# A change to a kernel

A Trainium2 kernel in raw Bass. Each change is traced through the code before it is run; then its result is given, and at the end why.

## The inputs

From the reference program:

~~~python
D_MODEL = 1024
BATCH = 1
SEQ = 1024
DEPTH = 1
D_MIX = D_MODEL
M_HEADS = 4
M_DH = 96
M_W = M_HEADS * M_DH
M_CHUNK = 64
M_CONV = 4
A_HEADS = 6
A_KV = 2
A_DH = 64
A_W = A_HEADS * A_DH
A_KVW = A_KV * A_DH
WINDOW = 128
S_HEADS = 4
S_DH = 64
S_W = S_HEADS * S_DH
S_BLOCK = 128
EPS = 1e-6
SPLITS = (M_W, M_W, M_HEADS, M_HEADS, M_W,
          A_W, A_KVW, A_KVW, A_W,
          S_W, S_W, S_W, S_W)
N_IN = int(sum(SPLITS))
OFFSETS = tuple(int(o) for o in np.cumsum(SPLITS)[:-1])
DEPTH_2 = 2
N_EVEN = (DEPTH_2 + 1) // 2
N_ODD = DEPTH_2 // 2
NSA_HEADS = 8
HEAD_DIM = 64
KV_GROUPS = 2
HEADS_PER_GROUP = NSA_HEADS // KV_GROUPS
N_BRANCH = 3
CMP_BLOCK = 32
CMP_STRIDE = 16
CMP_HIDDEN = 128
SEL_BLOCK = 64
SEL_TOPK = 8
WINDOW_2 = 512
Q_BLOCK = 128
FORCE_BONUS = 1e4
NEG = -1e30
POOL_WIDTH = D_MODEL // 2
POOL_WINDOWS = (2, 4, 8, 16)
POOL_GROUPS = len(POOL_WINDOWS)
POOL_GROUP_DIM = POOL_WIDTH // POOL_GROUPS
NSA_WIDTH = NSA_HEADS * HEAD_DIM
CONV_WIDTH = 31
def setup_inputs(seed=0):
    out = dict(first_inputs(seed))
    for name, value in second_inputs(seed + 1).items():
        if name != "x":
            out[name + "_2"] = value
    return out
def setup_inputs(seed=0):
    import zlib
    import numpy as np
    out = dict(_drawn_inputs(seed))
    spreads = {}
    factors = {'g_post': 2.948,
     'm_conv_b': 6.396,
     'm_b_i': 64.0,
     'm_norm_g': 4.623,
     'm_skip': 7.615,
     'a_sinks': 43.937,
     'cmp_pos_k_2': 29.645,
     'conv_b_pw1_2': 6.078,
     'conv_b_dw_2': 3.332,
     'conv_ln_b_2': 6.388,
     'conv_b_pw2_2': 3.951,
     'cmp_pos_v_2': 3.131}
    for name, (base, spread) in spreads.items():
        noise = np.random.default_rng([zlib.crc32(name.encode()), seed]).standard_normal(out[name].shape)
        drawn = base * np.exp(spread * noise) if base else spread * noise
        out[name] = __import__('jax').numpy.asarray(drawn.astype(out[name].dtype))
    for name, factor in factors.items():
        out[name] = (out[name] * factor).astype(out[name].dtype)
    return out
~~~

## The kernel

This version passes the check below. Parts that the changes do not touch are left out, as marked.

~~~python
import concourse.bass as bass
from concourse import mybir
from contextlib import ExitStack
F32 = mybir.dt.float32
F32R = mybir.dt.float32r
ALU = mybir.AluOpType
ACT = mybir.ActivationFunctionType
AX = mybir.AxisListType
P = 128
S = 1024
D = 1024
KC = D // P
TB = S // P
EPS = 1e-6
LN_EPS = 1e-5
NEG = -1e30
BIGF = 3e38
M_H, M_D, M_CONV = 4, 96, 4
M_W = M_H * M_D
A_H, A_D, A_W, A_KVW = 6, 64, 384, 128
S_H, S_D, S_W = 4, 64, 256
C_MU, C_MVG, C_MZ = 0, M_W, 2 * M_W + 2 * M_H
C_AQ = C_MZ + M_W
C_AK = C_AQ + A_W
C_AZ = C_AK + 2 * A_KVW
C_SQ = C_AZ + A_W
C_SK, C_SV, C_SZ = C_SQ + S_W, C_SQ + 2 * S_W, C_SQ + 3 * S_W
VGW = M_W + 2 * M_H
N_H, N_G, N_D = 8, 2, 64
N_CMP = 63
FF = 2816
FC = FF // P
CONV_W = 31
HALF = (1024 + CONV_W - 1) // 2
N_EVEN, N_ODD = 16, 15
GC = 256
G_N = FF // GC
G_T = 3 * G_N
SLOT = KC * VGW
(V_C, V_BMOD, V_GPRE, V_GPOST, V_MIX, V_FFN, V_BPW1, V_BDW, V_LNG, V_LNB, V_BPW2) = (
    0, 8, 32, 40, 48, 64, 80, 96, 104, 112, 120)
V_WDW, V_FINAL = 128, 376
V_CW, V_CB, V_NG, V_SKIP, V_PS = 384, 400, 404, 408, 412
V_POS = 416
N_COLS = 448
# ... lines 46 to 49 left out
def build(nc, x, c, w_mod, b_mod, g_pre, g_post, w_in, m_conv_w, m_conv_b, m_wq, m_wk, m_b_i, m_b_f,
# ... lines 51 to 55 left out
    with ExitStack() as ctx:
        base = (nc.sbuf_base + 31) // 32 * 32
        ARENA = 212480
        ctx.enter_context(nc.sbuf_tensor("arena", [P, ARENA // 4], F32))
        def place(name, shape, offset, dtype=F32):
            size = 4
            for n in shape[1:]:
                size *= n
            assert offset + size <= ARENA, name
            return nc.alloc_sbuf_tensor_at(name, shape, dtype, offset=base + offset)
        def sem(name):
            return ctx.enter_context(nc.semaphore(name))
        A_RING = 4 * KC * S
        A_SC = A_RING + 4 * 2 * SLOT
        A_SMALL = A_SC + 4 * 4 * S
        A_MAIN = A_SMALL + 4352
        A_BIG = A_MAIN + 4 * KC * S
        A_DISTS = A_BIG + 4 * FC * S
        xt = place("xt", [P, KC, S], 0)
        qt = place("qt", [P, N_H, S], 0, F32R)
        ring = place("ring", [P, 2, SLOT], A_RING)
        sc = place("sc", [P, 4, S], A_SC)
        cols = place("cols", [P, N_COLS], A_SMALL)
        ident = place("ident", [P, P], A_SMALL + 1792)
        ones = place("ones", [P, P], A_SMALL + 2304)
        stat = place("stat", [P, 16, 4], A_SMALL + 2816)
        misc = place("misc", [P, 288], A_SMALL + 3072)
        ht = place("ht", [P, KC, S], A_MAIN)
# ... lines 84 to 93 left out
        PASSES = ((0, 0), (1, 0), (0, 1))
# ... lines 95 to 97 left out
        ps = ctx.enter_context(nc.psum_tensor("ps", [P, 4096], F32))
        def bank(b, n=1):
            return ps[:, 512 * b:512 * (b + n)]
        def part(a, shape=None, parts=P):
            n = 1
            for s_ in shape:
                n *= s_
            v = big[0:parts, a:a + n]
            if len(shape) == 2:
                return v.rearrange("p (a b) -> p a b", a=shape[0])
            if len(shape) == 3:
                return v.rearrange("p (a b c) -> p a b c", a=shape[0], b=shape[1])
            return v
# ... lines 111 to 146 left out
        hid = part(21024, (2, N_CMP + 1))
        hbias = part(21152, (2,))
        cdist = part(21156, (TB, N_CMP))
        force = part(21664, (TB, 16))
        imp = part(21792, (16 * 6,))
        psum_p = part(21888, (2, 68))
        pw_rc = part(22024, (16,))
        den = part(22040, (4, 4))
        flat_ht = ht[:, :, :].rearrange("p a b -> p (a b)")
        crow = flat_ht[:, 2112:2624].rearrange("p (g n) -> p g n", g=2)
        oacc = flat_ht[:, 2624:3648].rearrange("p (i n) -> p i n", i=2)
        pt = sc[:, 2:4, :].rearrange("p a b -> p (a b)")
        w2k, w2v = misc[:, 64:192], misc[:, 192:256]
        zp = part(0, (KC, 2, HALF))
        zc = part(8432, (KC, S))
        tap_tiles = sc[:, 0:2, :].rearrange("p a b -> p (a b)")[:, 0:2 * CONV_W * 32].rearrange(
            "p (c t n) -> p c t n", c=2, t=CONV_W)
        stacked = sc[:, 2, 0:32]
        quarter_sums = [part(17648 + 512 * i, (512,)) for i in range(7)] + [sc[:, 2, 512:1024]]
        sg = part(16624, (S,))
        later = part(21616, (HALF - 1,))
        sum_taps = part(22144, (N_EVEN, KC))
        s = Signals()
        s.w_used = sem("w_used")
        s.par_in = sem("par_in")
        s.x_in = sem("x_in")
        s.small_in = sem("small_in")
        s.const_ok = sem("const_ok")
        s.stage_end = sem("stage_end")
        s.tr_done = sem("tr_done")
        s.tr_free = sem("tr_free")
        s.cols_ok = sem("cols_ok")
        s.c_act = sem("c_act")
        s.mod_done = sem("mod_done")
        s.sq_ready = sem("sq_ready")
        s.sq_used = sem("sq_used")
        s.rs_ready = sem("rs_ready")
        s.sum_done = sem("sum_done")
        s.h_mul = sem("h_mul")
        s.h_hi = sem("h_hi")
        s.h_ok = sem("h_ok")
        s.x_add = sem("x_add")
        s.w_hi = sem("w_hi")
        s.w_split = sem("w_split")
        s.act_hi = sem("act_hi")
        s.act_ready = sem("act_ready")
        s.pad_ok = sem("pad_ok")
        s.diag_ok = sem("diag_ok")
        s.conv_out = sem("conv_out")
        s.zc_ok = sem("zc_ok")
# ... lines 197 to 275 left out
        T_IN = len(tiles)
        tiles += [6, 2, 1, 1, 2, 1, 1, 1, 1]
        T_QK = len(tiles)
        tiles += [2]
        T_OUT = len(tiles)
        tiles += [2] * 4
        T_NIN = len(tiles)
        NIN_TILES = "kv_c w1 q q w1 k v u u".split()
        tiles += [{"kv_c": 1, "w1": 1, "q": 4, "k": 2, "v": 2, "u": 1}[kind] for kind in NIN_TILES]
        T_POOL = len(tiles)
        tiles += [1]
        T_MIX = len(tiles)
        tiles += [1] * 4
        T_F = []
# ... lines 290 to 296 left out
        def freed(t):
            split_before = sum(max(0, min(G_T, t - 1 - t0)) for t0 in T_F)
            if any(t0 <= t - 2 < t0 + G_T for t0 in T_F):
                return s.w_split, split_before
            return s.w_used, t - 1 - split_before
        def slot(t, parts=P):
            return ring[0:parts, t % 2, :]
        def tile_of(t, k, n):
            return slot(t)[:, 0:k * n].rearrange("p (k n) -> p k n", k=k)
        win_v = w_in[0].rearrange("(k p) n -> p k n", p=P)
        nin_v = nsa_w_in_2[0].rearrange("(k p) n -> p k n", p=P)
        STAGES = ("loaded attention_in attended mlstm_in mlstm_rows mlstm_qk mlstm_scanned mlstm_out "
                  "y_1 x_1 mixer_in mixer_attended mixer_turned x_2 x_3 convolved conv_normed x_4 x_5").split()
        def stage(eng, name):
            eng.drain().then_inc(s.stage_end, 1)
            eng.wait_ge(s.stage_end, 4 * (STAGES.index(name) + 1))
        J_IN = 0
        J_IN2 = J_IN + 3 + 3 + 3 + 2 + 4 + 2
        J_OUT = J_IN2 + 4 + 4 + 4
        J_NIN = J_OUT + 8
        J_MIX = J_NIN + 2 + 4 + 2 + 4 + 4
        J_PW2 = J_MIX + 8
        def a_slope(h):
            return 2.0 ** (-8.0 * (h + 1) / A_H)
        def n_slope(h):
            return 2.0 ** (-(h + 1))
        def unit(kind, i, h, q, k, w, v, dist=None, slope=1.0, gate=None, g=0, first=True, last=True):
            un = Unit()
            un.kind, un.i, un.h, un.q, un.k, un.w, un.v = kind, i, h, q, k, w, v
            un.dist, un.slope, un.gate, un.g = dist, slope, gate, g
            un.block = ("swa", "stick").index(kind) * TB + i if kind in ("swa", "stick") else 2 * TB + i
            un.first, un.last = first, last
            return un
        def rows_of(half):
            return slice(64 * half, 64 * half + 64)
# ... lines 332 to 381 left out
        N_NSA = len(nsa_units)
        N_SWA = len(swa_units)
        N_FIRST = N_SWA + len(stick_units)
        LAG, LAG_STICK = 2, 3
        N_PAR = 21
        N_F, N_PW = (0, FC + KC), FC
        N_A = (0, FC)
        N_DOWN = (8, 8 + 8 * G_N)
        LAST = 1 + 3 * (G_N - 1) + 1
        PE_CONV = (KC - 2, KC - 1)
        H_MUL = {0: 0, 3: 8, 5: 16, 6: 24}
        H_OK = {0: 0, 2: 8, 3: 16, 4: 24, 5: 32, 6: 40, 7: 48}
        def weights_row(n):
            return first_rows[:, n % 4, :]
        def block_end(units, i):
            return i == len(units) - 1 or units[i + 1].i != units[i].i
        x_kept = nc.dram_tensor("x_kept", [P, KC, S], F32)[:, :, :]
        block = ctx.enter_context(nc.Block())
        @block.sync
        def _(sp):
            def load(dst, src, arrived):
                sp.dma_start(dst, src).then_inc(arrived, 16)
            for half in range(2):
                load(big[:, 4096 * half:4096 * half + 4096].rearrange("p (t d) -> p t d", d=D),
                     x[0].rearrange("(t p) d -> p t d", p=P)[:, 4 * half:4 * half + 4, :], s.x_in)
            def rows(v, n, w=P):
                return v.rearrange("(a b) -> a b", b=w)
# ... lines 409 to 439 left out
            def tile(t, *pairs):
                if t >= 2:
                    sp.wait_ge(*freed(t))
                for dst, src in pairs:
                    load(dst, src, w_ready[t % 2])
            def joined(t, src, pieces):
                w, at, pairs = tile_of(t, KC, sum(n for _, n in pieces)), 0, []
                for c0, n in pieces:
                    pairs.append((w[:, :, at:at + n], src[:, :, c0:c0 + n]))
                    at += n
                tile(t, *pairs)
# ... lines 451 to 537 left out
        def _(pe):
            mm = pe.matmul
            def need(t):
                pe.wait_ge(w_ready[t % 2], arrives[t])
            def group(j):
                if j >= 2:
                    pe.wait_ge(g_free[j % 2], j // 2)
                return bank(2 * (j % 2), 2)
            def feature_chunk(j, w, kk, src, m, norm=None):
                o = group(j)
                for half in range(2):
                    for k in range(kk):
                        if norm is not None and half == 0:
                            pe.wait_ge(s.h_ok, H_OK[norm] + k + 1)
                        last = mm(o[0:m, 512 * half:512 * half + 512], w(k), src(k)[:, 512 * half:512 * half + 512],
                                  start=k == 0, stop=k == kk - 1)
                last.then_inc(s.g_out, 1)
            def used():
                pe.drain().then_inc(s.w_used, 1)
            pe.wait_ge(s.const_ok, 2)
            pe.wait_ge(s.par_in, 16 * N_PAR)
            for i, (n, o) in enumerate(((128, 0), (128, 128), (128, 256), (32, V_CW), (32, V_POS))):
                last = pe.transpose(ps[:, o:o + n], sc[0:n, 0, P * i:P * i + P], ident[0:n, 0:n])
            last.then_inc(s.tr_done, 1)
            pe.wait_ge(s.x_in, 32)
            for k in range(KC):
                b = 2 + 2 * (k % 2)
                if k >= 2:
                    pe.wait_ge(s.tr_free, k - 1)
                for t in range(TB):
                    last = pe.transpose(ps[:, 512 * b + P * t:512 * b + P * t + P],
                                        big[:, D * t + P * k:D * t + P * k + P], ident[:, :])
                last.then_inc(s.tr_done, 1)
            def norm_sum(n):
                pe.wait_ge(s.sq_used, 8 * n + 8)
                for half in range(2):
                    last = mm(bank(6 + half), ones[:, :], sc[:, 2, 512 * half:512 * half + 512], start=True, stop=True)
                last.then_inc(s.sum_done, 1)
            norm_sum(0)
            pe.wait_ge(s.w_used, KC)
            for n in range(24):
                last = mm(ps[:, 512 + n:513 + n], mod_sum[:, P * n:P * n + P], ones[:, 0:1], start=True, stop=True)
            last.then_inc(s.mod_done, 1)
            stage(pe, "loaded")
            hs = lambda k: ht[:, k, :]
            j = [J_IN]
            def wide(t, n, c0, m, count, norm=None):
                w = tile_of(t, KC, n)
                for i in range(count):
                    feature_chunk(j[0], lambda k: w[:, k, c0 + m * i:c0 + m * i + m], KC, hs, m,
                                  norm if i == 0 else None)
                    j[0] += 1
            def tokens(t, n, c0, m, per, stride):
                w = tile_of(t, KC, n)
                for i in range(TB // per):
                    o = group(j[0])
                    for b in range(per):
                        for k in range(KC):
                            last = mm(o[:, stride * b:stride * b + m], ht[:, k, P * (per * i + b):P * (per * i + b) + P],
                                      w[:, k, c0:c0 + m], start=k == 0, stop=k == KC - 1)
                    last.then_inc(s.g_out, 1)
                    j[0] += 1
# ... lines 600 to 606 left out
            def attention(units, n0, lag):
                N = len(units)
# ... lines 609 to 747 left out
            def compressed_tokens(kv):
                for g in range(2):
                    pe.wait_ge(s.cmp_hid, 2 * kv + g + 1)
                    if kv:
                        pe.wait_ge(s.cmp_copied, g + 1)
                    o = (3584, 3136)[g]
                    if kv == 0:
                        last = mm(ps[:, o:o + N_CMP], w2k, hid[:, g, 0:N_CMP], start=True, stop=True)
                    else:
                        last = mm(ps[0:N_CMP, o:o + 64], hid[:, g, 0:N_CMP], w2v, start=True, stop=True)
                    last.then_inc(s.cmp_h2, 1)
# ... lines 759 to 822 left out
            def n_heads(i):
                t = nsa_turn[i]
                pe.wait_ge(s.o_made, i + 1)
                pe.wait_ge(s.n_copied, t - 1)
                for c_ in range(4):
                    last = pe.transpose(ps[:, 2048 + 512 * (t % 2) + P * c_:2048 + 512 * (t % 2) + P * c_ + P],
                                        oacc[:, i % 2, P * c_:P * c_ + P], ident[:, :])
                last.then_inc(s.n_turned, 1)
# ... lines 831 to 853 left out
            def product(t0, j0, norm=None, src=hs):
                for i in range(4):
                    t = t0 + i
                    need(t)
                    w = tile_of(t, KC, 256)
                    for m in range(2):
                        feature_chunk(j0 + 2 * i + m, lambda k: w[:, k, P * m:P * m + P], KC, src, P,
                                      norm if i + m == 0 else None)
                    used()
# ... lines 863 to 880 left out
            def split_mm(o, part_, w, rows, start, stop):
                return mm(o, w, rows, start=start and part_ == 0, stop=stop and part_ == 2)
# ... lines 883 to 922 left out
            def ffn(l, norm):
                gates_and_ups(l, 0, 0, norm)
                with nc.tensor.Fori(0, (G_N - 1) // 2) as i:
                    for r in range(2):
                        gates_and_ups(l, i, 1 + r)
                        downs(l, i, r, True)
                downs(l, 0, G_N - 1, False)
# ... lines 930 to 937 left out
            def tap_sums(c_, parity):
                n = PE_CONV[c_]
                for t in range(CONV_W):
                    plane, m = (t + parity) % 2, (t + parity) // 2
                    for i in range(4):
                        rows = slice(32 * i, 32 * i + 32)
                        j_ = t % 4
                        last = mm(bank(4 * parity + i)[32 * j_:32 * j_ + 32, :], tap_tiles[rows, c_, t, :],
                                  zp[rows, n, plane, m:m + 512], start=t < 4, stop=t >= CONV_W - 4)
                last.then_inc(s.conv_out, 1)
            def fold(c_, parity):
                pe.wait_ge(s.conv_taken, 2 * c_ + parity + 1)
                for i in range(4):
                    last = mm(bank(4 * parity)[32 * i:32 * i + 32, :], stacked, quarter_sums[4 * parity + i],
                              start=True, stop=True)
                last.then_inc(s.fold_out, 1)
# ... lines 954 to 966 left out
            for k in range(KC):
                if k in PE_CONV:
                    pe.wait_ge(s.zc_ok_pe, 2 * PE_CONV.index(k) + 2)
                else:
                    pe.wait_ge(s.zc_ok, k + 1)
                for half in range(2):
                    last = mm(bank(2 + half), ones[:, :], zc[:, k, 512 * half:512 * half + 512],
                              start=k == 0, stop=k == KC - 1)
            last.then_inc(s.mean_done, 1)
            stage(pe, "convolved")
            for k in range(KC):
                pe.wait_ge(s.sq_ready, 8 * 5 + k + 1)
                for half in range(2):
                    last = mm(bank(6 + half), ones[:, :], sc[:, k % 2, 512 * half:512 * half + 512],
                              start=k == 0, stop=k == KC - 1)
                last.then_inc(s.sq_used, 1)
            stage(pe, "conv_normed")
            product(T_PW2, J_PW2, norm=5)
            norm_sum(6)
            stage(pe, "x_4")
            ffn(1, 6)
            norm_sum(7)
            stage(pe, "x_5")
            pe.wait_ge(s.h_ok, H_OK[7] + 8)
            for t in range(TB):
                if t >= 2:
                    pe.wait_ge(s.out_ready, t - 1)
                for k in range(KC):
                    last = pe.transpose(ps[:, 1024 * (t % 2) + P * k:1024 * (t % 2) + P * k + P],
                                        ht[:, k, P * t:P * t + P], ident[:, :])
                last.then_inc(s.ft_done, 1)
        @block.scalar
        def _(a):
            f = a.activation
            chained = [0]
            def chain(ins):
                chained[0] += 1
                ins.then_inc(s.act_chain, 1)
                a.wait_ge(s.act_chain, chained[0])
            a.wait_ge(s.cols_ok, 1)
            f(misc[:, 8:16], cols[:, V_C:V_C + 8], ACT.Silu).then_inc(s.c_act, 1)
            def square(n, k, src):
                if 8 * n + k >= 2:
                    a.wait_ge(s.sq_used, 8 * n + k - 1)
                f(sc[:, k % 2, :], src[:, k, :], ACT.Square).then_inc(s.sq_ready, 1)
            def root(n, eps=EPS):
                if n == 5:
                    a.wait_ge(s.sq_used, 8 * n + 8)
                else:
                    a.wait_ge(s.sum_done, n + 1 - (n > 5))
                f(sc[:, 3, :], bank(6, 2), ACT.Sqrt, bias=eps, scale=1.0 / D).then_inc(s.rs_ready, 1)
            for k in range(KC):
                a.wait_ge(s.tr_free, k + 1)
                if k == 0:
                    a.wait_ge(s.tr_done, 1)
                square(0, k, xt)
            root(0)
            stage(a, "loaded")
            for k in range(KC):
                a.wait_ge(s.h_mul, k + 1)
                f(ht[:, k, :], ht[:, k, :], ACT.Identity, bias=misc[:, 16 + k:17 + k]).then_inc(s.h_ok, 1)
            def copy_out(j, jobs):
                for outs, m, per, stride, pieces, funcs, scale in jobs:
                    a.wait_ge(s.g_out, j + 1)
                    src = bank(2 * (j % 2), 2)[0:m, :]
# ... lines 1032 to 1053 left out
            def copy_pt(n, un):
                a.wait_ge(s.pt_done, n + 1)
                if n >= 2:
                    a.wait_ge(s.pv_done, n - 1)
                e = min(P, un.w)
                blocks = (un.w + P - 1) // P
                f(sc[0:e, 2 + n % 2, 0:P * blocks], ps[0:e, 2048:2048 + P * blocks], ACT.Copy).then_inc(s.pt_copied, 1)
            def soft_attention(units, n0):
                N = len(units)
                for i in range(N + LAG):
                    if i < N:
                        un, n = units[i], n0 + i
                        a.wait_ge(s.l_done, n + 1)
                        r = stat[:, n % 16, :]
                        row = weights_row(n)[:, 0:un.w]
                        f(r[:, 3:4], misc[:, 2 + un.h:3 + un.h], ACT.Exp, bias=r[:, 0:1])
                        f(row, row, ACT.Exp, bias=r[:, 0:1], scale=-1.0, accum_out=r[:, 1:2]).then_inc(s.exp_done, 1)
                    if i >= LAG:
                        copy_pt(n0 + i - LAG, units[i - LAG])
            def stick_attention(units, n0):
                N = len(units)
# ... lines 1075 to 1104 left out
            chain(f(hr(2), hr(2), ACT.Exp, scale=-1.0))
            f(hr(2), hr(2), ACT.Ln, bias=1.0).then_inc(s.rows_b, 1)
            a.wait_ge(s.rows_c, 1)
            f(sc[32:36, 0, :], sc[32:36, 0, :], ACT.Exp)
# ... lines 1109 to 1112 left out
            for n in range(2 * M_H):
                a.wait_ge(s.qk_done, n + 1)
                dst = mq[:, n, :] if n < M_H else mkt[:, n - M_H, :]
                f(dst, ps[0:M_D, 1024 * (n % 2):1024 * (n % 2) + 1024], ACT.Copy,
                  scale=M_D ** -0.5 if n < M_H else 1.0).then_inc(s.qk_copied, 1)
            stage(a, "mlstm_qk")
            for t in range(TB):
# ... lines 1120 to 1131 left out
            a.wait_ge(s.ms_sum, 1)
            f(mst[:, 3], mst[:, 2], ACT.Sqrt, bias=EPS, scale=1.0 / M_D).then_inc(s.ms_root, 1)
            stage(a, "mlstm_out")
            for k in range(KC):
# ... lines 1136 to 1141 left out
            for k in range(KC):
                a.wait_ge(s.x_add, k + 1)
                square(2, k, xt)
            a.dma_start(x_kept, xt[:, :, :]).then_inc(s.x_spilled, 16)
            root(2)
            stage(a, "x_1")
            def queries(j, i):
                a.wait_ge(s.g_out, j + 1)
                if i == 0:
                    a.wait_ge(s.x_spilled, 16)
                src = bank(2 * (j % 2), 2)
                f(qt[0:64, i, :], src[0:64, :], ACT.Copy, scale=N_D ** -0.5 / n_slope(i)).then_inc(s.q_high, 1)
                f(qt[64:128, 4 + i, :], src[64:128, :], ACT.Copy, scale=N_D ** -0.5 / n_slope(i + 4)).then_inc(s.q_high, 1)
            def keys(j, br):
                a.wait_ge(s.g_out, j + 1)
                src = bank(2 * (j % 2), 2)
                for g in range(2):
                    for half in range(2):
                        last = f(kt[64 * half:64 * half + 64, 4 * br + g, :], src[64 * g:64 * g + 64, :], ACT.Copy)
                last.then_inc(s.k_high, 1)
            def hidden_values(kv):
                a.wait_ge(s.cmp_bias, kv + 1)
                if kv:
                    a.wait_ge(s.cmp_h2, 2)
                for g in range(2):
                    f(hid[:, g, 0:N_CMP], ps[:, 2048 + 512 * g:2048 + 512 * g + N_CMP], ACT.Gelu_apprx_tanh,
                      bias=hbias[:, kv:kv + 1]).then_inc(s.cmp_hid, 1)
            for kv, pairs in enumerate((pairs_k, pairs_v)):
                j = J_NIN + kv
# ... lines 1171 to 1189 left out
            def n_exps(un):
                a.wait_ge(s.n_biased, un.n + 1)
                r = stat[:, un.n % 16, :]
                if un.kind == "cmp":
                    for m in range(4):
                        row = crow[:, un.g, 64 * m:64 * m + N_CMP]
                        last = f(row, row, ACT.Exp, bias=r[:, m:m + 1], scale=-1.0)
                    last.then_inc(s.c_exp, 1)
                else:
                    row = ht[:, 4 + un.row % 4, 0:un.w]
                    f(row, row, ACT.Exp, bias=r[:, 0:1], scale=-1.0).then_inc(s.n_exp, 1)
            def n_copies(un):
                for m, (_, blocks) in enumerate(un.pieces):
                    t, p_ = un.turn + m, un.piece + m
                    a.wait_ge(s.n_turned, t + 1)
                    if p_ >= 4:
                        a.wait_ge(s.n_summed, p_ - 3)
                    f(pt[:, 512 * (p_ % 4):512 * (p_ % 4) + P * blocks],
                      ps[:, 2048 + 512 * (t % 2):2048 + 512 * (t % 2) + P * blocks], ACT.Copy).then_inc(s.n_copied, 1)
            for step in range(N_NSA + 6):
                if step < N_NSA:
                    n_exps(nsa_units[step])
                if step == N_NSA:
                    a.dma_start(xt[:, :, :], x_kept).then_inc(s.x_back, 16)
                if 0 <= step - 2 < N_NSA:
                    n_copies(nsa_units[step - 2])
# ... lines 1216 to 1222 left out
            for g in range(4):
                a.wait_ge(s.pool_mm, g + 1)
                f(ht[:, 4 + g, :], ps[:, 2048 + 1024 * (g % 2):3072 + 1024 * (g % 2)], ACT.Copy,
                  scale=cols[:, V_PS + g:V_PS + g + 1]).then_inc(s.pool_copied, 1)
            stage(a, "mixer_turned")
            def product_squares(n, j0):
                for k in range(KC):
                    j = j0 + k
                    a.wait_ge(g_free[j % 2], j // 2 + 1)
                    square(n, k, xt)
                root(n)
            product_squares(3, J_MIX)
            stage(a, "x_2")
            def gates(l, i, group_):
                for m in range(2):
                    n = N_F[l] + 2 * group_ + m
                    a.wait_ge(s.gate_out, i * 4 + (n + 1))
                    if group_:
                        a.wait_ge(s.act_ready, i * 4 + (N_A[l] + 2 * group_ + m - 1))
                    f(sc[:, m, :], bank(2 * m, 2), ACT.Silu).then_inc(s.gate_free, 1)
            def ffn(l, norm):
                for k in range(KC):
                    a.wait_ge(s.h_mul, H_MUL[norm] + k + 1)
                    f(h_part[0][:, k, :], sc[:, k % 2, :], ACT.Copy).then_inc(s.h_hi, 1)
                gates(l, 0, 0)
                with nc.scalar.Fori(0, (G_N - 1) // 2) as i:
                    for r in range(2):
                        gates(l, i, 1 + r)
                for k in range(KC):
                    a.wait_ge(s.down_free, N_DOWN[l] + 8 * (G_N - 1) + k + 1)
                    square(norm + 1, k, xt)
                root(norm + 1)
# ... lines 1255 to 1257 left out
            for n in range(KC):
                a.wait_ge(s.gate_out, N_PW + n + 1)
                a.wait_ge(s.up_free, N_PW + n + 1)
                f(sg, bank(0, 2), ACT.Sigmoid, bias=cols[:, V_BPW1 + 8 + n:V_BPW1 + 9 + n]).then_inc(s.gate_free, 1)
            for c_, n in enumerate(PE_CONV):
                for parity in range(2):
# ... lines 1264 to 1267 left out
                for parity in range(2):
                    a.wait_ge(s.fold_out, 2 * c_ + parity + 1)
                    f(zc[:, n, :].rearrange("p (m two) -> p two m", two=2)[:, parity, :], bank(4 * parity), ACT.Identity,
                      bias=cols[:, V_BDW + n:V_BDW + n + 1]).then_inc(s.zc_ok_pe, 1)
            a.wait_ge(s.mean_done, 1)
            f(sc[:, 2, :], bank(2, 2), ACT.Copy, scale=1.0 / D).then_inc(s.mean_copied, 1)
            stage(a, "convolved")
            for k in range(KC):
# ... lines 1276 to 1278 left out
            for k in range(KC):
                a.wait_ge(s.h_mul, H_MUL[5] + k + 1)
                f(ht[:, k, :], zc[:, k, :], ACT.Silu, bias=cols[:, V_LNB + k:V_LNB + k + 1],
                  scale=cols[:, V_LNG + k:V_LNG + k + 1]).then_inc(s.h_ok, 1)
            stage(a, "conv_normed")
            product_squares(6, J_PW2)
# ... lines 1285 to 1293 left out
        def _(v):
# ... lines 1295 to 1297 left out
            def chain(ins):
                chained[0] += 1
                ins.then_inc(s.dve_chain, 1)
                v.wait_ge(s.dve_chain, chained[0])
            def paired(ins):
                chained[0] += 1
                ins.then_inc(s.dve_chain, 1)
                v.wait_ge(s.dve_chain, chained[0] - 1)
# ... lines 1306 to 1308 left out
            def sum_square(n, k):
                v.wait_ge(s.sq_ready, 8 * n + k + 1)
                if k == 0:
                    v.tensor_copy(sc[:, 2, :], sc[:, 0, :]).then_inc(s.sq_used, 1)
                else:
                    v.wait_ge(s.sq_used, 8 * n + k)
                    tt(sc[:, 2, :], sc[:, 2, :], sc[:, k % 2, :], add).then_inc(s.sq_used, 1)
            def added_and_squared(n, put):
                for k in range(KC + 1):
                    if k < KC:
                        put(k)
                    if k >= 1:
                        sum_square(n, k - 1)
            v.wait_ge(s.tr_done, 1)
            v.tensor_copy(cols[:, :], ps[:, 0:N_COLS]).then_inc(s.cols_ok, 1)
            def turned(k):
                v.wait_ge(s.tr_done, k + 2)
                v.tensor_copy(xt[:, k, :], bank(2 + 2 * (k % 2), 2)).then_inc(s.tr_free, 1)
            added_and_squared(0, turned)
            v.wait_ge(s.cols_ok, 1)
            v.wait_ge(s.small_in, 96)
            v.wait_ge(s.c_act, 1)
            for k in range(KC):
                v.wait_ge(w_ready[k % 2], arrives[k])
                w = slot(k)[:, 0:3 * D]
                if k == 0:
                    ts(mod_sum, w, misc[:, 8:9], None, mul).then_inc(s.w_used, 1)
                else:
                    v.wait_ge(s.w_used, k)
                    stt(mod_sum, w, misc[:, 8 + k:9 + k], mod_sum, mul, add).then_inc(s.w_used, 1)
            v.tensor_scalar(misc[:, 56:62], misc[:, 2:8], -1.0, None, mul)
            v.wait_ge(s.mod_done, 1)
            chain(tt(misc[:, 16:40], ps[:, 512:536], cols[:, V_BMOD:V_BMOD + 24], add))
            stt(misc[:, 40:48], misc[:, 24:32], 1.0, cols[:, V_GPRE:V_GPRE + 8], add, mul)
            tt(misc[:, 48:56], misc[:, 32:40], cols[:, V_GPOST:V_GPOST + 8], mul)
            def root(n):
                v.wait_ge(s.rs_ready, n + 1)
                chain(v.reciprocal(sc[:, 3, :], sc[:, 3, :]))
            def scaled(src, g0, dst, gains=cols, made=s.h_ok):
                for k in range(KC):
                    stt(dst[:, k, :], src[:, k, :], gains[:, g0 + k:g0 + k + 1], sc[:, 3, :], mul, mul).then_inc(made, 1)
            root(0)
            stage(v, "loaded")
            scaled(xt, 40, ht, misc, s.h_mul)
            stage(v, "attention_in")
            def block_out(un, n):
                src = bank(6 + un.block % 2)
                t = slice(P * un.i, P * un.i + P)
                v.wait_ge(s.pv_done, n + 1)
                z = (az if un.kind == "swa" else sz)[:, :, t]
                tt(z, src[:, 0:P * z.shape[1]].rearrange("p (c t) -> p c t", t=P), z, mul).then_inc(s.o_free, 1)
            def divided(n, un):
                r = stat[:, n % 16, :]
                row = weights_row(n)[:, 0:un.w]
                v.wait_ge(s.exp_done, n + 1)
                chain(tt(r[:, 1:2], r[:, 1:2], r[:, 3:4], add))
                chain(v.reciprocal(r[:, 2:3], r[:, 1:2]))
                ts(row, row, r[:, 2:3], None, mul).then_inc(s.e_done, 1)
            def selection(i, g):
# ... lines 1368 to 1381 left out
            def soft_attention(units, n0):
                N = len(units)
# ... lines 1384 to 1399 left out
            def stick_attention(units, n0):
                N = len(units)
# ... lines 1402 to 1434 left out
            ts(hr(0), ps[0:4, 0:1024], misc[0:4, 0:1], None, add)
            ts(hr(1), ps[0:4, 1024:2048], misc[0:4, 1:2], None, add).then_inc(s.rows_a, 1)
            v.memset(hr(4), 1.0)
            chain(v.memset(sc[:, 0, :], 0.0))
# ... lines 1439 to 1456 left out
            for t in range(TB):
                v.wait_ge(s.ktok_done, t + 1)
                o = 2048 + 512 * (t % 2)
                tt(mk[:, t], ps[:, o:o + M_W].rearrange("p (h d) -> p h d", h=M_H),
                   rc[:, t, 96:100].unsqueeze(2).to_broadcast([P, M_H, M_D]), mul).then_inc(s.ktok_copied, 1)
            stage(v, "mlstm_qk")
            for t in range(TB):
# ... lines 1464 to 1467 left out
                sl = lambda b: ps[:, 512 * b:512 * b + 512].rearrange("p (h n) -> p h n", h=M_H)
                tt(row, sl(2 + t % 2), tri[:, :].unsqueeze(1).to_broadcast([P, M_H, P]), add).then_inc(s.md_done, 1)
                v.wait_ge(s.mexp_done, t + 1)
                tt(row, sl(t % 2), row, mul).then_inc(s.ms_weighted, 1)
# ... lines 1472 to 1491 left out
            v.wait_ge(s.ms_root, 1)
            chain(v.reciprocal(f1, f3))
            tt(hn[:, :, 0:M_D], hn[:, :, 0:M_D], wide(f1), mul).then_inc(s.ht_ready, 1)
            for n in range(2 * M_H):
# ... lines 1496 to 1499 left out
                    v.wait_ge(s.ms_root, 1)
                tmp = sc[0:M_D, 3, c_]
                stt(tmp, ps[0:M_D, 512 * (n % 2):512 * (n % 2) + 512], cols[0:M_D, V_NG + h:V_NG + h + 1],
                    cu[:, h, c_], mul, add).then_inc(s.ht_copied, 1)
                v.wait_ge(s.ht_copied, n + 1)
                tt(mz[:, h, c_], tmp, mz[:, h, c_], mul)
            stage(v, "mlstm_out")
            for k in range(KC):
                sum_square(1, k)
            root(1)
            stage(v, "y_1")
            def first_added(k):
                chain(stt(ht[:, k, :], ht[:, k, :], misc[:, 48 + k:49 + k], sc[:, 3, :], mul, mul))
                tt(xt[:, k, :], xt[:, k, :], ht[:, k, :], add).then_inc(s.x_add, 1)
            added_and_squared(2, first_added)
            root(2)
            stage(v, "x_1")
            scaled(xt, V_MIX, ht)
            v.wait_ge(s.pw_made, 1)
            v.reciprocal(pw_rc, pw_rc)
            def queries_low(j, i):
                src = bank(2 * (j % 2), 2)
                v.wait_ge(s.q_high, 2 * i + 1)
                stt(qt[64:128, i, :], src[0:64, :], N_D ** -0.5 / n_slope(i), qt[0:64, i, :].bitcast(F32), mul, sub)
                v.wait_ge(s.q_high, 2 * i + 2)
                stt(qt[0:64, 4 + i, :], src[64:128, :], N_D ** -0.5 / n_slope(i + 4), qt[64:128, 4 + i, :].bitcast(F32),
                    mul, sub).then_inc(g_free[j % 2], 1)
            def keys_low(j, br, count):
                src = bank(2 * (j % 2), 2)
                v.wait_ge(s.k_high, count)
                for g in range(2):
                    rows = slice(64 * g, 64 * g + 64)
                    for half in range(2):
                        ins = tt(kt[64 * half:64 * half + 64, 4 * br + 2 + g, :], src[rows, :],
                                 kt[rows, 4 * br + g, :].bitcast(F32), sub)
                ins.then_inc(g_free[j % 2], 1)
            def compressed_bias(kv):
                v.wait_ge(s.cmp_h1, kv + 1)
                v.tensor_copy(hbias[:, kv:kv + 1], ps[:, 3072:3073]).then_inc(s.cmp_bias, 1)
# ... lines 1539 to 1582 left out
            def c_normed(un):
                n = 2 * un.i + un.g
                row = crow[:, un.g, :].rearrange("p (r n) -> p r n", r=4)[:, :, 0:N_CMP]
                d = den[:, un.g, :]
                v.wait_ge(s.c_exp, n + 1)
                chain(v.tensor_reduce(d, row, AX.X, add))
                if un.i == 0:
                    chain(ts(d, d, 1e-30, None, mx))
                chain(v.reciprocal(d, d))
                tt(row, row, d.unsqueeze(2).to_broadcast([P, 4, N_CMP]), mul).then_inc(s.c_normed, 1)
                v.wait_ge(s.c_normed, n + 1)
                chain(v.tensor_reduce(psum_p[:, un.g, 4:4 + N_CMP], row.rearrange("p r n -> p n r"), AX.X, add))
# ... lines 1595 to 1626 left out
            stage(v, "mixer_turned")
            def add_product(j0, bias, norm):
                def put(k):
                    j = j0 + k
                    v.wait_ge(s.g_out, j + 1)
                    src = bank(2 * (j % 2), 2)
                    if bias is None:
                        ins = tt(xt[:, k, :], src, xt[:, k, :], add)
                    else:
                        ins = stt(xt[:, k, :], src, cols[:, bias + k:bias + k + 1], xt[:, k, :], add, add)
                    ins.then_inc(g_free[j % 2], 1)
                added_and_squared(norm, put)
                root(norm)
# ... lines 1640 to 1642 left out
            def split_tile(l, i, q):
                t = T_F[l] + q
                v.wait_ge(w_ready[t % 2], i * 48 + arrives[t])
                raw = slot(t)[:, 0:KC * GC]
                v.tensor_copy(w_part[0][:, t % 2, :], raw).then_inc(s.w_hi, 1)
                v.wait_ge(s.w_hi, i * 6 + (G_T * l + q + 1))
                tt(w_part[1][:, t % 2, :], raw, w_part[0][:, t % 2, :].bitcast(F32), sub).then_inc(s.w_split, 1)
            def hidden(l, i, group_):
                for m in range(2):
                    n, c_ = N_F[l] + 2 * group_ + m, N_A[l] + 2 * group_ + m
                    v.wait_ge(s.up_out, i * 4 + (n + 1))
                    v.wait_ge(s.gate_free, i * 4 + (n + 2))
                    row = sc[:, 2 + m, :]
                    hi, lo = (act_part[p_][:, group_ % 2, m, :] for p_ in range(2))
                    tt(row, bank(4 + 2 * m, 2), sc[:, m, :], mul).then_inc(s.up_free, 1)
                    v.wait_ge(s.up_free, i * 4 + (n + 2))
                    v.tensor_copy(hi, row).then_inc(s.act_hi, 1)
                    v.wait_ge(s.act_hi, i * 4 + (c_ + 1))
                    tt(lo, row, hi.bitcast(F32), sub).then_inc(s.act_ready, 1)
            def add_down(l, i, group_, k):
                v.wait_ge(s.down_out, i * 16 + (N_DOWN[l] - 8 + 8 * group_ + k + 1))
                v.wait_ge(s.down_free, i * 16 + (N_DOWN[l] + 8 * (group_ - 1) + k + 1))
                tt(xt[:, k, :], bank(2 * (k % 4), 2), xt[:, k, :], add).then_inc(s.down_free, 1)
            def middle(l, i, group_, add_before=True):
                q = 3 * group_ - 1
                split_tile(l, i, q)
                if add_before:
                    for k in range(KC):
                        add_down(l, i, group_ - 2, k)
                split_tile(l, i, q + 1)
                v.wait_ge(s.gate_out, i * 4 + (N_F[l] + 2 * group_ + 2))
                split_tile(l, i, q + 2)
                hidden(l, i, group_)
            def ffn(l, norm, gain):
                t0 = T_F[l]
                split_tile(l, 0, 0)
                for k in range(KC + 1):
                    if k < KC:
                        if k >= 2:
                            v.wait_ge(s.h_ok, H_OK[norm] + k - 1)
                        stt(sc[:, k % 2, :], xt[:, k, :], cols[:, gain + k:gain + k + 1], sc[:, 3, :], mul, mul)\
                            .then_inc(s.h_mul, 1)
                    if k >= 1:
                        v.wait_ge(s.h_hi, 8 * l + k)
                        tt(h_part[1][:, k - 1, :], sc[:, (k - 1) % 2, :], h_part[0][:, k - 1, :].bitcast(F32), sub)\
                            .then_inc(s.h_ok, 1)
                split_tile(l, 0, 1)
                hidden(l, 0, 0)
                middle(l, 0, 1, add_before=False)
                middle(l, 0, 2)
                with nc.vector.Fori(0, (G_N - 3) // 2) as i:
                    for r in range(2):
                        middle(l, i, 3 + r)
# ... lines 1696 to 1714 left out
            def gated(n):
                v.wait_ge(s.up_out, N_PW + n + 1)
                v.wait_ge(s.gate_free, N_PW + n + 2)
                halves = zp[:, n, :, HALF - 512:].rearrange("p two m -> p m two")
                stt(halves, bank(2, 2).rearrange("p (m two) -> p m two", two=2), cols[:, V_BPW1 + n:V_BPW1 + n + 1],
                    sg.rearrange("p (m two) -> p m two", two=2), add, mul).then_inc(s.up_free, 1)
            def differences(n, rest):
                even, odd = zp[:, n, 0, :], zp[:, n, 1, :]
                v.wait_ge(s.up_free, N_PW + n + 2)
                chain(tt(rest, even[:, 1:], odd[:, 0:HALF - 1], sub))
                return tt(even, even, odd, sub)
            def convolve(n, steps):
# ... lines 1727 to 1729 left out
                for t in steps:
# ... lines 1731 to 1738 left out
                    else:
                        m = t - N_EVEN
                        if m < N_ODD:
                            paired(stt(other_ if m < N_ODD - 1 else out[:, 1, :], later[:, m:m + 512], tap(2 * m + 1, n),
                                       other_, mul, add))
                        ins = stt(acc if m < N_EVEN - 1 else out[:, 0, :], even[:, m:m + 512], tap(2 * m, n), acc, mul, add)
                        if m < N_EVEN - 1:
                            (paired if m < N_ODD - 1 else chain)(ins)
                        else:
                            ins.then_inc(s.zc_ok, 1)
            STEPS = 2 * N_EVEN
            gated(0)
            convolve(0, range(0, 24)); gated(1); convolve(0, range(24, STEPS))
            convolve(1, range(0, 20)); gated(2); convolve(1, range(20, STEPS))
            convolve(2, range(0, 14)); gated(3); convolve(2, range(14, STEPS))
            convolve(3, range(0, 12)); gated(4); convolve(3, range(12, STEPS))
            convolve(4, range(0, 8)); gated(5); convolve(4, range(8, STEPS))
            gated(6); convolve(5, range(0, 28)); gated(7); convolve(5, range(28, STEPS))
            stage(v, "convolved")
            v.wait_ge(s.mean_copied, 1)
            for k in range(KC):
                tt(zc[:, k, :], zc[:, k, :], sc[:, 2, :], sub).then_inc(s.xc_done, 1)
            root(5)
            for k in range(KC):
                tt(zc[:, k, :], zc[:, k, :], sc[:, 3, :], mul).then_inc(s.h_mul, 1)
            stage(v, "conv_normed")
            add_product(J_PW2, V_BPW2, 6)
            stage(v, "x_4")
            ffn(1, 6, V_FFN + 8)
            stage(v, "x_5")
            scaled(xt, V_FINAL, ht)
        @block.gpsimd
        def _(g):
            chained = [0]
            def chain(ins):
                chained[0] += 1
                ins.then_inc(s.pool_chain, 1)
                g.wait_ge(s.pool_chain, chained[0])
            def select(o, pattern, op, fill, base, mult):
                return g.affine_select(out=o, in_=o, pattern=pattern, compare_op=op, fill=fill, base=base,
                                       channel_multiplier=mult)
            g.memset(sc[:, 0, 384:512], 0.0).then_inc(s.const_ok, 1)
            g.memset(ones[:, :], 1.0)
            chain(g.memset(ident[:, :], 0.0))
            select(ident[:, :], [[-1, P]], ALU.not_equal, 1.0, 0, 1).then_inc(s.const_ok, 1)
            dist = ht[:, 0, 0:256]
            chain(g.iota(dist, [[-1, 256]], base=P, channel_multiplier=1, allow_small_or_imprecise_dtypes=True))
# ... lines 1786 to 1859 left out
_INS = ["x", "c", "w_mod", "b_mod", "g_pre", "g_post", "w_in", "m_conv_w", "m_conv_b", "m_wq", "m_wk", "m_b_i", "m_b_f",
# ... lines 1861 to 1864 left out
_OUTS = [((1, S, D), "float32")]
def kernel(**inputs):
# ... lines 1867 to 1872 left out
    for name in _INS:
        a = _np.ascontiguousarray(inputs[name])
        arrays[f"in_{name}_dram"] = a
        args.append(nc.dram_tensor(f"in_{name}_dram", a.shape, _mybir.dt.from_np(a.dtype), kind="ExternalInput").ap())
    for i, (shape, dtype) in enumerate(_OUTS):
        dt = _mybir.dt.from_np(_np.dtype(dtype))
        args.append(nc.dram_tensor(f"out_{i}_dram", shape, dt, kind="ExternalOutput").ap())
# ... lines 1880 to 1883 left out
~~~

## The check

Each version is built for the chip and then run in the instruction-level simulator with its race detector on. The run must end, and the outputs must be finite and agree with the reference within bounds. A version can fail by a data race, a semaphore race, a deadlock, NaN or inf, wrong values, a read of memory that it has not written, or a refusal by the build. The simulator fills memory that was never written with NaN and refuses most reads of bytes that still belong to an earlier tile.

## Change 1, to the kernel above

~~~diff
--- before.py
+++ after.py
@@ -156,6 +156,7 @@
         crow = flat_ht[:, 2112:2624].rearrange("p (g n) -> p g n", g=2)
         oacc = flat_ht[:, 2624:3648].rearrange("p (i n) -> p i n", i=2)
         pt = sc[:, 2:4, :].rearrange("p a b -> p (a b)")
+        root_sum, root_col = misc[:, 272:280], misc[:, 280:288]
         w2k, w2v = misc[:, 64:192], misc[:, 192:256]
         zp = part(0, (KC, 2, HALF))
         zc = part(8432, (KC, S))
@@ -181,6 +182,8 @@
         s.sq_ready = sem("sq_ready")
         s.sq_used = sem("sq_used")
         s.rs_ready = sem("rs_ready")
+        s.rs_made = sem("rs_made")
+        s.rs_wide = sem("rs_wide")
         s.sum_done = sem("sum_done")
         s.h_mul = sem("h_mul")
         s.h_hi = sem("h_hi")
@@ -568,16 +571,25 @@
                     last = pe.transpose(ps[:, 512 * b + P * t:512 * b + P * t + P],
                                         big[:, D * t + P * k:D * t + P * k + P], ident[:, :])
                 last.then_inc(s.tr_done, 1)
+            def spread(n):
+                pe.wait_ge(s.rs_made, n + 1)
+                for t in range(TB):
+                    last = mm(ps[:, 3072 + P * t:3072 + P * t + P], root_col[:, t:t + 1].to_broadcast([P, P]), ident[:, :],
+                              start=True, stop=True)
+                last.then_inc(s.rs_wide, 1)
             def norm_sum(n):
                 pe.wait_ge(s.sq_used, 8 * n + 8)
-                for half in range(2):
-                    last = mm(bank(6 + half), ones[:, :], sc[:, 2, 512 * half:512 * half + 512], start=True, stop=True)
+                for t in range(TB):
+                    last = mm(ps[:, 3072 + t:3073 + t], sc[:, 2, P * t:P * t + P], ones[:, 0:1], start=True, stop=True)
                 last.then_inc(s.sum_done, 1)
+                if n:
+                    spread(n)
             norm_sum(0)
             pe.wait_ge(s.w_used, KC)
             for n in range(24):
                 last = mm(ps[:, 512 + n:513 + n], mod_sum[:, P * n:P * n + P], ones[:, 0:1], start=True, stop=True)
             last.then_inc(s.mod_done, 1)
+            spread(0)
             stage(pe, "loaded")
             hs = lambda k: ht[:, k, :]
             j = [J_IN]
@@ -976,10 +988,11 @@
             stage(pe, "convolved")
             for k in range(KC):
                 pe.wait_ge(s.sq_ready, 8 * 5 + k + 1)
-                for half in range(2):
-                    last = mm(bank(6 + half), ones[:, :], sc[:, k % 2, 512 * half:512 * half + 512],
-                              start=k == 0, stop=k == KC - 1)
+                for t in range(TB):
+                    last = mm(ps[:, 3072 + t:3073 + t], sc[:, k % 2, P * t:P * t + P], ones[:, 0:1],
+                              start=k + t == 0, stop=k == KC - 1, skip_group_check=True)
                 last.then_inc(s.sq_used, 1)
+            spread(5)
             stage(pe, "conv_normed")
             product(T_PW2, J_PW2, norm=5)
             norm_sum(6)
@@ -1014,7 +1027,7 @@
                     a.wait_ge(s.sq_used, 8 * n + 8)
                 else:
                     a.wait_ge(s.sum_done, n + 1 - (n > 5))
-                f(sc[:, 3, :], bank(6, 2), ACT.Sqrt, bias=eps, scale=1.0 / D).then_inc(s.rs_ready, 1)
+                f(root_sum, ps[:, 3072:3072 + TB], ACT.Sqrt, bias=eps, scale=1.0 / D).then_inc(s.rs_ready, 1)
             for k in range(KC):
                 a.wait_ge(s.tr_free, k + 1)
                 if k == 0:
@@ -1343,10 +1356,11 @@
             tt(misc[:, 48:56], misc[:, 32:40], cols[:, V_GPOST:V_GPOST + 8], mul)
             def root(n):
                 v.wait_ge(s.rs_ready, n + 1)
-                chain(v.reciprocal(sc[:, 3, :], sc[:, 3, :]))
+                v.reciprocal(root_col, root_sum).then_inc(s.rs_made, 1)
+                v.wait_ge(s.rs_wide, n + 1)
             def scaled(src, g0, dst, gains=cols, made=s.h_ok):
                 for k in range(KC):
-                    stt(dst[:, k, :], src[:, k, :], gains[:, g0 + k:g0 + k + 1], sc[:, 3, :], mul, mul).then_inc(made, 1)
+                    stt(dst[:, k, :], src[:, k, :], gains[:, g0 + k:g0 + k + 1], bank(6, 2), mul, mul).then_inc(made, 1)
             root(0)
             stage(v, "loaded")
             scaled(xt, 40, ht, misc, s.h_mul)
@@ -1509,7 +1523,7 @@
             root(1)
             stage(v, "y_1")
             def first_added(k):
-                chain(stt(ht[:, k, :], ht[:, k, :], misc[:, 48 + k:49 + k], sc[:, 3, :], mul, mul))
+                chain(stt(ht[:, k, :], ht[:, k, :], misc[:, 48 + k:49 + k], bank(6, 2), mul, mul))
                 tt(xt[:, k, :], xt[:, k, :], ht[:, k, :], add).then_inc(s.x_add, 1)
             added_and_squared(2, first_added)
             root(2)
@@ -1680,7 +1694,7 @@
                     if k < KC:
                         if k >= 2:
                             v.wait_ge(s.h_ok, H_OK[norm] + k - 1)
-                        stt(sc[:, k % 2, :], xt[:, k, :], cols[:, gain + k:gain + k + 1], sc[:, 3, :], mul, mul)\
+                        stt(sc[:, k % 2, :], xt[:, k, :], cols[:, gain + k:gain + k + 1], bank(6, 2), mul, mul)\
                             .then_inc(s.h_mul, 1)
                     if k >= 1:
                         v.wait_ge(s.h_hi, 8 * l + k)
@@ -1760,7 +1774,7 @@
                 tt(zc[:, k, :], zc[:, k, :], sc[:, 2, :], sub).then_inc(s.xc_done, 1)
             root(5)
             for k in range(KC):
-                tt(zc[:, k, :], zc[:, k, :], sc[:, 3, :], mul).then_inc(s.h_mul, 1)
+                tt(zc[:, k, :], zc[:, k, :], bank(6, 2), mul).then_inc(s.h_mul, 1)
             stage(v, "conv_normed")
             add_product(J_PW2, V_BPW2, 6)
             stage(v, "x_4")
~~~

### Trace

1. The hunks in order.
- Names: `root_sum` = misc 272:280, `root_col` = misc 280:288.
- Semaphores `rs_made`, `rs_wide`.
- PE: `spread(n)` writes ps 3072:4096 (banks 6, 7). `norm_sum` writes eight columns 3072..3079 in bank 6, then calls `spread` when n is nonzero. `spread(0)` comes after `mod_done`.
- PE norm 5: eight accumulating columns per k, then `spread(5)`.
- ACT root: Sqrt of ps 3072:3080 into `root_sum`.
- DVE root: reciprocal into `root_col`, then a wait on `rs_wide`.
- DVE `scaled`, `first_added`, `ffn` and the zc product read `bank(6, 2)` instead of `sc[:, 3, :]`.

2. Placement. `misc` is [P, 288], so 288 is its exact end; in bytes it ends at 3072 + 1152 = 4224 of 4352. Printed users of misc are 0:64, `w2k` 64:192 and `w2v` 192:256. No printed line names 272:288; whether a left-out line does cannot be told. `root_sum` is written by ACT before DVE reads it, and `root_col` by DVE before PE reads it, so no unwritten bytes are read.

3. The arithmetic. `mm(ps[:, 3072 + t:...], sc[:, 2, P*t:...], ones[:, 0:1])` computes lhsT.T @ rhs, K=128, M=128, N=1: partition m receives the sum for token 128t+m. For t=0 these are tokens 0..127, for t=7 tokens 896..1023. Spread: lhsT[k, m] = r[k], rhs = ident, so out[m, n] = r[n] on every partition, at column 128t+n. That is the same layout as the old `sc[:, 3, :]`. The scale 1/D and `eps` are unchanged. A stationary operand with step 0 is an ordinary element step within a partition; `ones` and `ident` are covered by `const_ok` 2.

4. Written bits. In `norm_sum` each column has start and stop in one matmul. Each start clears bank 6's bits but not its data, so earlier columns keep their values. The Trainium skill's PSUM page says only bits are cleared. In `spread`, each 128-column piece is also a single complete product; pieces t=0..3 fall in bank 6 and 4..7 in bank 7, none crossing a bank.

5. Norm 5 accumulation. `start=k + t == 0`: does column 1 add to stale data? At k=0, t=0 the start clears bank 6 over all four quadrants, since M=128. Then t=1..7 at k=0 find clear bits and overwrite; at k=1..7 every column adds. This is the idiom the skill's PSUM page gives for several groups in one bank, with disjoint columns. With start per column at k=0 the sums would also begin cleanly, but interleaving is handled here. `skip_group_check=True` accompanies this.

6. Handshake, n=0. PE: `norm_sum(0)` waits sq_used 8, gives sum_done 1. ACT waits sum_done 1, gives rs_ready 1. DVE finishes the eight modulation tiles, waits mod_done, then rs_ready 1, and gives rs_made 1. PE must give mod_done before blocking: `last.then_inc(s.mod_done, 1)` precedes `spread(0)`, which explains the `if n`. Then rs_wide 1 frees DVE, and all reach "loaded". There is no cycle.

7. Middle and last. n=1..4: sum_done n+1, rs_ready n+1, rs_made n+1, rs_wide n+1. n=5: ACT waits sq_used 48, given by PE at k=7; `spread(5)` waits rs_made 6. n=6 has sum_done 6 (`n + 1 - 1`) and rs_made 7; n=7 gives 7 and 8. Each new semaphore has one incrementing engine and one waiting engine.

8. Reuse of the small columns. Does spread overwrite 3072:3080 under ACT's Sqrt? Sqrt completion gives rs_ready, DVE waits it, the reciprocal gives rs_made, PE waits it: ordered. ACT's next write of `root_sum` waits a PE increment issued after the rs_made wait. DVE's next write of `root_col` comes after rs_wide, which the last matmul raises; MATMULs complete in program order according to the TensorE page.

9. Removed `chain` on the reciprocal. `chained[0]` simply does not advance there, so later `chain` and `paired` values stay consistent. The `misc[:, 40:48]` write before root(0) is completed by `stage`'s drain and stage_end wait. For zc in norm 5, the subtractions reach ACT through xc_done, then PE and back through rs_ready.

10. Lifetime of banks 6 and 7, norms 0 and 1. After "loaded" PE fills groups in banks 0..3; attention uses `bank(6 + un.block % 2)` only past "attention_in", which DVE reaches after `scaled`. For norm 1, `first_added(7)` reads the banks and is chained; `norm_sum(2)` waits sq_used 24, raised by a later DVE instruction. Closed.

11. Norm 2. After "x_1" the compression code reads ps 3072 for `hbias` and writes 3136 and 3584. Could PE write 3072 while DVE is scaling? The producing matmul is left out, but `NIN_TILES` puts kv_c ahead of w1, and H_OK[2] + 8 = 16 needs all eight `scaled` instructions. With PE order that precedes it; the exact wait is unseen.

12. Norms 3 and 6, the tightest place. `hidden` shows ups in `bank(4 + 2 * m, 2)`, so m=1 writes banks 6, 7, and DVE's eight `stt` read them in the same stage. `gates_and_ups` is left out. Gates use banks 0..3. Up weights come from the second tile, and `split_tile(l, 0, 1)` stands after the whole k loop, following the last `stt`. PE cannot have up weights until then, and the tt giving each h_ok also follows its `stt`. Closed on printed DVE order.

13. Norms 4, 5 and 7. Pointwise conv uses banks 0..3 (`bank(0, 2)`, `bank(2, 2)`); tap sums in banks 4..7 need zp, made from normalized h. Norm 5's product reads the banks before "conv_normed". Norm 7: final transposes use ps 0..2047 and wait H_OK[7] + 8. Before norm 4's and norm 7's sums, down k=7 in banks 6, 7 is added before the squares that lead to sq_used.

14. Operand rules. Each DVE instruction has one PSUM tensor input (`bank(6, 2)`) beside an SBUF one. PE reads SBUF only, ACT may read PSUM, and GpSimd is not involved.

15. Weighing. No printed line shows a fault. The riskiest access is ffn's `stt` on `bank(6, 2)` against the up matmuls; `split_tile(l, 0, 1)` after the loop closes it. What remains is a left-out user of misc 272:288 or a left-out PE write to bank 6. The forecast is a pass.

Verdict before the run: it passes the check (chance of passing: 80 in 100).

### Result

The version passed the check. It also gave the right result on a Trainium2 chip.

## Why change 1 passed

A near version deadlocked:

~~~text
DeadlockException: Deadlock detected!
simulate(): machine quiescent with 44 timeline(s) still parked — deadlock:
  core 0 I-10961: parked on SemWait { wait: SyncWait { sync_type: semaphore, id: 110, ant_name: Some("mod_done"), wait_mode: sem_ge_imm, wait_value: Some(1), wait_reg: None }, receive_overhead_ns: 7 }
  core 0 I-128: parked on SemWait { wait: SyncWait { sync_type: semaphore, id: 100, ant_name: Some("w_used"), wait_mode: sem_ge_imm, wait_value: Some(9), wait_reg: None }, receive_overhead_ns: 0 }
[cut]
~~~

From that version to this one:

~~~diff
--- before.py
+++ after.py
@@ -583,5 +583,6 @@
                     last = mm(ps[:, 3072 + t:3073 + t], sc[:, 2, P * t:P * t + P], ones[:, 0:1], start=True, stop=True)
                 last.then_inc(s.sum_done, 1)
-                spread(n)
+                if n:
+                    spread(n)
             norm_sum(0)
             pe.wait_ge(s.w_used, KC)
@@ -589,4 +590,5 @@
                 last = mm(ps[:, 512 + n:513 + n], mod_sum[:, P * n:P * n + P], ones[:, 0:1], start=True, stop=True)
             last.then_inc(s.mod_done, 1)
+            spread(0)
             stage(pe, "loaded")
             hs = lambda k: ht[:, k, :]
~~~

The easiest place to break is norm 0. DVE runs `v.wait_ge(s.mod_done, 1)` before `root(0)`, and only `root(0)` raises `rs_made`, which `spread` awaits on PE. PE must therefore issue the modulation matmuls before it blocks. The guard `if n:` keeps `spread(0)` out of `norm_sum(0)`, and the separate `spread(0)` after `last.then_inc(s.mod_done, 1)` keeps that order. This rule comes from the code.

The near version called `spread(n)` unconditionally. PE waited for `rs_made` 1 while DVE waited for `mod_done` 1. I-10961 is parked on `mod_done`, which matches. I-128, parked on `w_used` 9, is likely the weight loader: DVE's eight tiles give 8, and the ninth comes from PE after this point. The cut message prints no `rs_made` wait, so PE's half is likely, drawn from the code.

Bank reuse also holds. ACT's Sqrt of the eight columns raises `rs_ready`, DVE's reciprocal raises `rs_made`, and only then does PE overwrite banks 6 and 7. In norm 5, `start=k + t == 0` clears bank 6's bits once, so the other columns first overwrite and then add, as the PSUM page of the Trainium skill describes.

The trace in hindsight. The forecast was right. Step 6 decided it: `mod_done` "precedes `spread(0)`".

Step 5 is false in "With start per column at k=0 the sums would also begin cleanly": each start clears the whole bank's bits, so after t=7 columns 0 to 6 would be overwritten at k=1 and lose their k=0 terms (not run).

Step 13 is false in "tap sums in banks 4..7": `bank(4 * parity + i)` covers banks 0..3 for parity 0 and 4..7 for parity 1. The order it drew still holds.

Steps 9, 11, 12 and 13 leaned on left-out lines: the `xc_done` wait, the `hbias` matmul, the up-weight tile and norm 4's users. The passing run found no conflict there, nor in misc 272:288; the chip run gave the right result.

To carry over. When a norm's reciprocal gains a PE step that waits on DVE, list what DVE awaits from PE before that reciprocal, and check that PE issues it before the new wait. When columns of one bank accumulate interleaved in the same 32-partition quadrants, check that no matmul there but the first has start.
